# A change to a kernel

A Trainium2 kernel in raw Bass. Each change is traced through the code before it is run; then its result is given, and at the end why.

## The inputs

From the reference program:

~~~python
D_MODEL = 1024
BATCH = 1
SEQ = 1024
DEPTH = 1
DEC_BATCH = 8
DEC_SEQ = 1
PAST_LEN = 512
PAGE_SIZE = 128
HEAD_DIM = 64
DIL_GROUPS = ((128, 1), (512, 4), (2048, 16))
HEADS_PER_GROUP = 4
N_ATTN_HEADS = HEADS_PER_GROUP * len(DIL_GROUPS)
ATTN_W = N_ATTN_HEADS * HEAD_DIM
ATTN_OUT_W = HEADS_PER_GROUP * HEAD_DIM
STRIDE_STEPS = 128
CHUNK = 128
SG_GROUPS = 4
SG_GROUP_W = 128
SG_W = SG_GROUPS * SG_GROUP_W
D_FF = -(-8 * D_MODEL // (3 * 256)) * 256
IN_W = 3 * ATTN_W + 2 * SG_W + 2 * D_MODEL
EPS = 1e-6
SCALE = HEAD_DIM ** -0.5
NEG = -1e30
kernel_name = 'gated_dilated_attn_gmlp_decoder_step'
_drawn_inputs = setup_inputs
def setup_inputs(seed: int = 0) -> dict:
    key = jax.random.key(seed)
    ks = jax.random.split(key, 24)
    f32 = jnp.float32
    def nrm(k, shape, scale):
        return jax.random.normal(k, shape, f32) * scale
    def gain(k, shape):
        return 1.0 + 0.05 * jax.random.normal(k, shape, f32)
    cache_len = [min(w, PAST_LEN) for (w, _) in DIL_GROUPS]
    return {
        'x_prompt': nrm(ks[0], (BATCH, SEQ, D_MODEL), 1.0),
        'x_sample': nrm(ks[1], (DEC_BATCH, DEC_SEQ, D_MODEL), 1.0),
        'cache_win0': nrm(ks[2], (DEPTH, DEC_BATCH, cache_len[0], 2, HEADS_PER_GROUP, HEAD_DIM), 1.0),
        'cache_win1': nrm(ks[3], (DEPTH, DEC_BATCH, cache_len[1], 2, HEADS_PER_GROUP, HEAD_DIM), 1.0),
        'cache_win2': nrm(ks[4], (DEPTH, DEC_BATCH, cache_len[2], 2, HEADS_PER_GROUP, HEAD_DIM), 1.0),
        'g_mix_pre': gain(ks[5], (DEPTH, D_MODEL)),
        'g_mix_post': gain(ks[6], (DEPTH, D_MODEL)),
        'g_ffn_pre': gain(ks[7], (DEPTH, D_MODEL)),
        'g_ffn_post': gain(ks[8], (DEPTH, D_MODEL)),
        'w_in': nrm(ks[9], (DEPTH, D_MODEL, IN_W), D_MODEL ** -0.5),
        'ln_v_g': gain(ks[10], (DEPTH, SG_W)),
        'ln_v_b': nrm(ks[11], (DEPTH, SG_W), 0.02),
        'w_sg': nrm(ks[12], (DEPTH, SG_GROUPS, CHUNK, CHUNK), 0.5 * CHUNK ** -0.5),
        'b_sg': 1.0 + nrm(ks[13], (DEPTH, SG_GROUPS, CHUNK), 0.1),
        'w_proj_attn': nrm(ks[14], (DEPTH, ATTN_OUT_W, D_MODEL), ATTN_OUT_W ** -0.5),
        'w_proj_sg': nrm(ks[15], (DEPTH, SG_W, D_MODEL), SG_W ** -0.5),
        'w_out': nrm(ks[16], (DEPTH, D_MODEL, D_MODEL), D_MODEL ** -0.5),
        'w_gate': nrm(ks[17], (DEPTH, D_MODEL, D_FF), D_MODEL ** -0.5),
        'w_up': nrm(ks[18], (DEPTH, D_MODEL, D_FF), D_MODEL ** -0.5),
        'w_down': nrm(ks[19], (DEPTH, D_FF, D_MODEL), D_FF ** -0.5),
    }
def setup_inputs(seed=0):
    import zlib
    import numpy as np
    out = dict(_drawn_inputs(seed))
    spreads = {}
    factors = {'ln_v_b': 2.759}
    for name, (base, spread) in spreads.items():
        noise = np.random.default_rng([zlib.crc32(name.encode()), seed]).standard_normal(out[name].shape)
        drawn = base * np.exp(spread * noise) if base else spread * noise
        out[name] = __import__('jax').numpy.asarray(drawn.astype(out[name].dtype))
    for name, factor in factors.items():
        out[name] = (out[name] * factor).astype(out[name].dtype)
    return out
~~~

## The kernel

This version passes the check below. Parts that the changes do not touch are left out, as marked.

~~~python
from contextlib import ExitStack
import concourse.bass as bass
from concourse import mybir
ALU = mybir.AluOpType
ACT = mybir.ActivationFunctionType
F32 = mybir.dt.float32
F32R = mybir.dt.float32r
BF16 = mybir.dt.bfloat16
I32 = mybir.dt.int32
P = 128
D = 1024
KD = D // P
SEQ = 1024
NS = 8
NT = SEQ + NS
TG = NT // 3
HD = 64
SLOTS = 4
GROUPS = 3
AW = 768
# ... lines 21 to 27 left out
CKEYS = (128, 128, 32)
# ... lines 29 to 40 left out
FG = 4
# ... lines 42 to 50 left out
        self.eng, self.sem, self.n, self.term = eng, sem, 0, 0
# ... lines 52 to 63 left out
def build(nc, A, O):
    ctx = ExitStack()
    sem = lambda name: ctx.enter_context(nc.semaphore(name))
    base = (nc.sbuf_base + 31) // 32 * 32
    RB = KD * NT * 4
    R = [base + RB * i for i in range(5)]
    W = base + 5 * RB
    R4 = base + 4 * RB
    X = R4 + RB
    W = nc.sbuf_usable_end // 32 * 32 - 6 * 4096
    XEND = W
    def at(name, shape, dt, off):
        n = 4 if dt in (F32, F32R, I32) else 2
        for s in shape[1:]:
            n *= s
        assert off + n <= nc.sbuf_usable_end, (name, off, n)
        return nc.alloc_sbuf_tensor_at(name, shape, dt, offset=off), off + (n + 31) // 32 * 32
    with ctx:
# ... lines 82 to 84 left out
        h_hi, _ = at("h_hi", [P, KD, NT], F32R, R[0])
        h_lo, _ = at("h_lo", [P, KD, NT], F32R, R[1])
        xT, _ = at("xT", [P, KD, NT], F32, R[0])
        oa_hi, _o = at("oa_hi", [P, 2, NT], F32R, R[1])
        oa_lo, _o = at("oa_lo", [P, 2, NT], F32R, _o)
        pt, _o = at("pt", [P, 4, TG], F32, _o)
        f_hi, _ = at("f_hi", [P, KD, NT], F32R, R[1])
        mb, _ = at("mb", [P, KD, NT], F32, R[2])
        m_hi, _ = at("m_hi", [P, KD, NT], F32R, R[2])
        f_lo, _ = at("f_lo", [P, KD, NT], F32R, R[2])
        uv, _ = at("uv", [P, 8, NT], F32, R[3])
        ob_hi, _o = at("ob_hi", [P, 4, NT], F32R, R[3])
        ob_lo, _ = at("ob_lo", [P, 4, NT], F32R, _o)
        m_lo, _ = at("m_lo", [P, KD, NT], F32R, R[3])
        y2, _ = at("y2", [P, KD, NT], F32, R[3])
        g_pre, _o = at("g_pre", [P, D], F32, R[2])
        lnvg, _o = at("lnvg", [P, SGW], F32, _o)
        lnvb, _o = at("lnvb", [P, SGW], F32, _o)
        bsg, _o = at("bsg", [P, 4, P], F32, _o)
        wsg, _o = at("wsg", [P, 4, P], F32, _o)
        wsT, _o = at("wsT", [P, 4, P], F32, _o)
        vc, _o = at("vc", [P, 4, P], F32, _o)
        vt, _o = at("vt", [P, SGW], F32, _o)
        mixt, _o = at("mixt", [P, 4, P], F32, _o)
        w00, _o = at("w00", [NS, 8], F32, _o)
        vw, _o = at("vw", [NS, SGW], F32, _o)
        iot, _o = at("iot", [P, 256], I32, _o)
        iom, _o = at("iom", [P, 256], I32, _o)
        gpack, _o = at("gpack", [24, P], F32, _o)
        assert _o <= R[3]
        oaT, _o = at("oaT", [P, 2, NT], F32, R[3])
        pr, _o = at("pr", [P, 2, 1152], F32, _o)
        prT, _o = at("prT", [P, 9, P], F32, _o)
        qst, _o = at("qst", [P, 2, 2, GROUPS, P], F32, _o)
        otok, _o = at("otok", [P, 2, P], F32, _o)
        gt, _o = at("gt", [P, 2, TG], F32, _o)
        m_now, _o = at("m_now", [P, 4, P], BF16, _o)
        assert _o <= R[4]
        cv, _o = at("cv", [P, 24, 256], F32, R[3] + 2 * NT * 4)
        assert _o <= R[4]
        qk, _o = at("qk", [P, 6, NT], F32, R4)
        vtok, _o = at("vtok", [P, 25, P], F32, _o)
        kst, _ = at("kst", [P, 16, P], F32, _o)
        vT, VTO = at("vT", [P, GROUPS, NT], F32, _o)
        ga, _ = at("ga", [P, KD, NT], F32, R4)
        y1, _ = at("y1", [P, KD, NT], F32, R4)
        a_hi, _o = at("a_hi", [P, FG, NT], F32R, R4)
        a_lo, _ = at("a_lo", [P, FG, NT], F32R, _o)
        xin = [at(f"xin{i}", [P, D], F32, R4 + 4096 * i)[0] for i in range(8)]
        xins, _ = at("xins", [P, D], F32, X)
        m_main, _o = at("m_main", [P, 7, P], BF16, VTO)
        m_edge, _o = at("m_edge", [P, 32, 7], BF16, _o)
        m_far, _o = at("m_far", [P, 2, 256], BF16, _o)
        e_now, _o = at("e_now", [P, 32, 4], BF16, _o)
        ident, _o = at("ident", [P, P], F32, _o)
        ones, _o = at("ones", [P, P], F32, _o)
        gains, _o = at("gains", [P, 3, KD], F32, _o)
# ... lines 142 to 149 stand in the diff
        spT, _o = at("spT", [P, 6, 32], F32, _o)
# ... lines 151 to 156 stand in the diff
        xres, _ = at("xres", [P, D], F32, X)
        acc, _o = at("acc", [P, 3, TG], F32, X + 6 * TG * 4)
        diag, _o = at("diag", [P, 3, P], F32, _o)
        sq, _o = at("sq", [P, 2, TG], F32, _o)
        assert _o <= VTO, (_o, VTO)
        diag2, _ = at("diag2", [P, 3, P], F32, VTO)
        r2, _ = at("r2", [P, 3, TG], F32, X + 6 * TG * 4)
        yt, _ = at("yt", [P, 8, D], F32, R4)
        yts, _ = at("yts", [NS, D], F32, X)
        bank = [nc.alloc_psum_tensor(f"bank{i}", [P, 512], F32) for i in range(3)]
        psA = nc.alloc_psum_tensor("psA", [P, 512], F32)
        psB = nc.alloc_psum_tensor("psB", [P, 512], F32)
        psC = nc.alloc_psum_tensor("psC", [P, 512], F32)
        psT = [nc.alloc_psum_tensor(f"psT{i}", [P, 512], F32) for i in range(2)]
# ... lines 171 to 178 stand in the diff
        free = [sem(f"bank_free{i}") for i in range(3)]
        dve_s, act_s, pool_s = sem("dve_step"), sem("act_step"), sem("pool_step")
        x_in = [sem(f"x_landed{i}") for i in range(9)]
        gpre_in, small_in, gains_in = sem("g_pre_landed"), sem("small_landed"), sem("gains_landed")
        ident_s, masks_s, gains_t, gains_s = sem("ident_done"), sem("masks_done"), sem("gains_turned"), sem("gains_done")
        x_sq, x_v, x_sd, x_g, x_h, x_t, x_hi, x_lo = [sem("x_" + s) for s in (
            "squared", "var", "sd", "gained", "scaled", "turned", "hi", "lo")]
        uv_s = sem("uv_copied")
        tril_s, ws_t, ws_c = sem("w_sg_masked"), sem("w_sg_turned"), sem("w_sg_copied")
        ln_u, ln_v, ln_t, ln_var, ln_sd, ln_n, ln_mix, ln_o, ln_hi, ln_lo, ln_w, ln_wt = [sem("ln_" + s) for s in (
            "gelu_u", "gelu_v", "turned", "var", "sd", "normalised", "mixed", "gated", "hi", "lo", "weighted", "wturned")]
        sgv_out = sem("sg_v_stored")
        kv_t, kv_d = sem("kv_turned"), sem("kv_stored")
        kv_c = [sem("kv_copied_act"), sem("kv_copied_dve")]
# ... lines 193 to 202 stand in the diff
        xr_in = [sem(f"x_again{i}") for i in range(9)]
        xr_t = sem("x_again_turned")
        xr_c = [sem("x_again_copied_act"), sem("x_again_copied_dve")]
        y1_s, y1_q, y1_a = sem("y1_copied"), sem("y1_squared"), sem("y1_summed")
        n_s, n_v, n_sd, n_d, n_b = [[sem(f"norm{i}_{name}") for i in range(3)] for name in ("sum", "var", "sd", "diag", "spread")]
        r2_s = sem("norm1_copied")
        iota_s, far_s = sem("iota_done"), sem("m_far_started")
        x1_t, x1_s, x1_q, x1_a = sem("x1_term"), sem("x1_done"), sem("x1_squared"), sem("x1_summed")
        f_t, f_h, f_l = sem("f_scaled"), sem("f_hi"), sem("f_lo")
        ff_sg, ff_h, ff_l = sem("ff_silu"), sem("ff_hi"), sem("ff_lo")
        y2_q, y2_a = sem("y2_squared"), sem("y2_sq_summed")
        z_t, z_turn, z_out = sem("z_term"), sem("z_turned"), sem("z_stored")
        z_s = [sem("z_done_dve"), sem("z_done_pool")]
        z_c = [sem("z_copied_act"), sem("z_copied_dve")]
        block = ctx.enter_context(nc.Block())
        tgc = [slice(TG * t, TG * t + TG) for t in range(3)]
        NOFF = (0, P, TG - P)
# ... lines 220 to 223 left out
        def _(sp):
            w_in = A["w_in"][0]
            def load_w(u, par, src, kc):
                if not isinstance(u, int) or u >= 2:
                    sp.wait_ge(w_lo_s, u - 1)
                sp.dma_start(w_raw[par][:].rearrange("p (k c) -> p k c", k=kc), src).then_inc(w_in_s[par], 16)
            xp = A["x_prompt"][0].rearrange("(t p) d -> t p d", p=P)
            xs = A["x_sample"].rearrange("b s d -> (b s) d")
            for t in range(8):
                sp.dma_start(xin[t][:], xp[t]).then_inc(x_in[t], 16)
                if t == 0:
                    sp.dma_start(g_pre[:], A["g_mix_pre"][0:1, :].broadcast_to([P, D])).then_inc(gpre_in, 16)
                if t in (2, 3):
                    load_w(t - 2, t - 2, chunks(w_in, 0, 8, U_COL + P * (t - 2), P), 8)
            sp.dma_start(xins[0:NS, :], xs).then_inc(x_in[8], 16)
            for j, n in enumerate(("g_mix_post", "g_ffn_pre", "g_ffn_post")):
                sp.dma_start(gpack[8 * j:8 * j + 8, :], A[n][0].rearrange("(k p) -> k p", p=P)).then_inc(gains_in, 16)
            sp.dma_start(lnvg[:], A["ln_v_g"][0:1, :].broadcast_to([P, SGW])).then_inc(small_in, 16)
            sp.dma_start(lnvb[:], A["ln_v_b"][0:1, :].broadcast_to([P, SGW])).then_inc(small_in, 16)
            sp.dma_start(bsg[:].rearrange("p g t -> p (g t)"),
                         A["b_sg"].rearrange("l g t -> l (g t)").broadcast_to([P, SGW])).then_inc(small_in, 16)
            sp.dma_start(wsg[:], A["w_sg"][0].rearrange("g t s -> t g s")).then_inc(small_in, 16)
# ... lines 246 to 257 left out
            def store_kv(pair):
                sp.wait_ge(kv_c[0], 6 * (pair + 1))
                sp.wait_ge(kv_c[1], 5 * (pair + 1))
                for g, name in enumerate(("kv_prompt_g0", "kv_prompt_g1", "kv_prompt_g2")):
                    for kv in range(2):
                        dst = O[name][0, 0, :, kv, 2 * pair:2 * pair + 2, :].rearrange("s h d -> s (h d)")
                        src = vtok if kv else kst
                        for half in ((0, 1) if g == 2 else (1,)):
                            for r in range(4):
                                if kv:
# ... lines 268 to 270 left out
                                if g == 0:
                                    sp.dma_start(dst[r:P:4, :], src[96:128, tile, :]).then_inc(kv_d, 16)
                                else:
                                    first = 512 * half if g == 2 else 0
                                    sp.dma_start(dst[first + r:first + 512:4, :], src[:, tile, :]).then_inc(kv_d, 16)
            load_qkv(0)
            for i in range(4):
                u = U0["pb"] + i
                load_w(u, u % 2, chunks(A["w_proj_sg"][0], 0, 4, 256 * i, 256), 4)
                if i == 1:
                    sp.wait_ge(ln_n, 9)
                    sp.dma_start(O["sg_v_sample"][0, :, 0, :], vt[0:NS, :]).then_inc(sgv_out, 16)
# ... lines 283 to 285 left out
                load_w(u, u % 2, chunks(w_in, 0, 8, GB_COL + P * i, P), 8)
            load_qkv(1)
            for i in range(4):
                u = U0["gb1"] + i
                load_w(u, u % 2, chunks(w_in, 0, 8, GB_COL + P * (4 + i), P), 8)
                if i == 1:
# ... lines 292 to 302 stand in the diff
                load_w(u, u % 2, chunks(w_in, 0, 8, GA_COL + P * i, P), 8)
                if i == 1:
# ... lines 305 to 316 stand in the diff
            for i in range(2):
                u = U0["pa"] + i
                load_w(u, u % 2, chunks(A["w_proj_attn"][0], 0, 2, 512 * i, 512), 2)
            def x_again(t):
                rows, dst = (P, xre[t]) if t < 8 else (NS, xres)
                sp.dma_start(dst[0:rows, :], xp[t] if t < 8 else xs).then_inc(xr_in[t], 16)
            for i in range(8):
                u = U0["wo"] + i
                load_w(u, u % 2, chunks(A["w_out"][0], 0, 8, P * i, P), 8)
                if i == 1:
                    sp.wait_ge(m_l, 24)
# ... lines 328 to 331 left out
            with sp.Fori(0, ROUNDS) as i:
# ... lines 333 to 346 left out
            for q, t in enumerate(Z_ORDER):
                sp.wait_ge(z_c[0], min(2 * q + 2, q + 6))
                if q >= 5:
                    sp.wait_ge(z_c[1], q - 4)
                dst, src = (yp[t], yt[:, t, :]) if t < 8 else (O["y_sample"].rearrange("b s d -> (b s) d"), yts[:])
                sp.dma_start(dst, src).then_inc(z_out, 16)
            sp.wait_ge(z_out, 144)
            sp.wait_ge(kv_d, 16 * 64)
            sp.wait_ge(s_out, 48)
            sp.wait_ge(sgv_out, 16)
        @block.tensor
        def _(pe):
            mm = nc.tensor.matmul
            def turn(out, in_):
                k = in_.shape[0]
                return nc.tensor.transpose(out, in_, ident[0:k, 0:k])
# ... lines 363 to 366 left out
            def job(m, par, b, tg, kc, width, hi, lo, out=None, wait=True, aside=None):
                if wait:
                    pe.wait_ge(free[tg], m + 1)
# ... lines 370 to 385 left out
            def pair(U, M, hi, lo, after_pair, before=None, aside={}):
                for n in range(6):
# ... lines 388 to 392 left out
                    if n >= 3:
                        pe.wait_ge(free[(n - 3) // 2], M + (n - 3) % 2 + 2)
                    elif after_pair:
                        pe.wait_ge(free[(n + 3) // 2], M - 2 + (n + 3) % 2 + 2)
                    else:
                        pe.wait_ge(free[n], M + 1)
                    job(M + j, (U + j) % 2, 0, tg, 8, P, hi, lo, bank[n % 3], wait=False, aside=aside.get(n))
            def after_pair(M):
                return lambda tg: pe.wait_ge(free[(3 + tg) // 2], M + (3 + tg) % 2 + 2)
# ... lines 402 to 406 left out
            def first_pair(tg):
                for j in range(2):
# ... lines 409 to 412 left out
                    if n >= 3:
                        pe.wait_ge(free[(n - 3) // 2], (n - 3) % 2 + 2)
                    job(j, j, 0, tg, 8, P, h_hi, h_lo, bank[n % 3], wait=False)
            for t in range(9):
                src, rows = (xin[t], P) if t < 8 else (xins, NS)
# ... lines 418 to 427 left out
            turn(psC[:, 0:24], gpack[:, :]).then_inc(gains_t, 1)
            pe.wait_ge(tril_s, 4)
            for g in range(4):
                ins = turn(psT[0][:, P * g:P * g + P], wsg[:, g, :])
            ins.then_inc(ws_t, 1)
            for tg in range(3):
                pe.wait_ge(free[tg], 3)
# ... lines 435 to 437 left out
            def kv_turns(pair):
                for tg in range(3):
                    pe.wait_ge(free[tg], M0[f"qkv{pair}"] + 10)
                n = 0
                tiles = []
                for g in range(GROUPS):
                    tiles += [vT[:, g, 512 * hh + r:512 * hh + 512:4] for hh in range(2) for r in range(4)]
                    if g == 0:
                        tiles.append(vT[:, 0, 384:512])
                lots = [tiles[4 * a:4 * a + 4] for a in range(7)]
                keys = [qk[:, 3 + g, 256 * r + 128:256 * r + 256] for g in range(2) for r in range(4)]
# ... lines 449 to 459 stand in the diff
                pe.wait_ge(ln_v, c + 1)
                if c == 0:
                    pe.wait_ge(ws_c, 1)
                for g in range(4):
                    ins = turn(psT[0][0:n, P * g:P * g + P], vc[:, g, 0:n])
                ins.then_inc(ln_t, 1)
            def ln_mixing(c):
                if c == 0:
                    pe.wait_ge(ws_c, 1)
                if c < 8:
                    pe.wait_ge(ln_n, c + 1)
                    if c:
                        pe.wait_ge(ln_o, c)
                    for g in range(4):
                        ins = mm(psA[:, P * g:P * g + P], vt[:, P * g:P * g + P], wsT[:, g, :], start=True, stop=True)
                else:
                    pe.wait_ge(ln_w, 1)
                    pe.wait_ge(ln_o, 8)
                    for g in range(4):
                        ins = turn(psA[:, P * g:P * g + NS], vw[:, P * g:P * g + P])
# ... lines 480 to 493 left out
            def attention(pair, U, M):
                def scores(i, n):
                    r, hh, e = 2 * i + n // 4, n // 2 % 2, n % 2
                    N, T = 16 * pair + 8 * i + n, 8 * pair + 4 * i + n // 2
# ... lines 498 to 524 left out
                def pv(i, n):
                    r, hh, e = 2 * i + n // 4, n // 2 % 2, n % 2
                    N = 16 * pair + 8 * i + n
# ... lines 528 to 540 left out
                def oturn(i, t):
# ... lines 542 to 544 left out
                    turn(psO[:, 384:512], otok[:, t % 2, :]).then_inc(at_ot, 1)
                def gates(i, n):
                    for c in gate_chunks(n):
                        q, k = c // KD, c % KD
                        if k == 0:
                            if q % 3 == 0:
                                pe.wait_ge(w_lo_s, U + 2 * i + q // 3 + 1)
                            pe.wait_ge(free[q % 3], M + 2 * i + q // 3 + 1)
                            pe.wait_ge(free[(q - 2) % 3], M + 2 * i + (q - 2) // 3 + 2)
# ... lines 554 to 557 left out
                pe.wait_ge(kv_c[0], 6 * (pair + 1))
                pe.wait_ge(kv_c[1], 5 * (pair + 1))
                pe.wait_ge(free[2], M + 1)
                with pe.Fori(0, 2) as i:
                    scores(i, 0)
                    gates(i, 0)
                    for n in range(1, 9):
                        if n < 8:
                            scores(i, n)
# ... lines 567 to 572 left out
                pe.wait_ge(at_oc, 8 * pair + 9)
                for tg in range(3):
                    pe.wait_ge(free[tg], M + 5)
            attention(0, U0["gb0"], M0["gb0"])
            for j in range(9):
                u = U0["qkv1"] + j
# ... lines 579 to 632 stand in the diff
                    for g in range(GROUPS):
                        ins = turn(psC[0:32, 288 + 8 * g:296 + 8 * g], sst[0:NS, 1, 32 * g:32 * g + 32])
                    ins.then_inc(s_rows, 1)
                elif j == 7 and tg == 0:
                    pe.wait_ge(s_pn, 1)
                    turn(psA[:, 0:32], ssr[:, 0:128])
                    turn(psA[:, 32:64], ssr[:, 128:256])
                    turn(psA[0:32, 64:96], ssr[:, 256:288])
                    for g in range(GROUPS):
                        ins = turn(psA[0:NS, 96 + 32 * g:128 + 32 * g], ssr[:, 288 + 8 * g:296 + 8 * g])
                    ins.then_inc(s_pt, 1)
                elif j == 7 and tg == 1:
                    pe.wait_ge(s_ptc, 3)
                    pe.wait_ge(sv_in, 16 * 24)
                    first = True
                    for g in range(GROUPS):
                        for p in range(2):
                            out = psB[:, 16 * p:16 * p + 16].rearrange("k (n e) -> k n e", e=2)
                            w = spT[0:NS, 3 + g, :].rearrange("k (n s) -> k n s", s=4)[:, :, 2 * p:2 * p + 2]
                            mm(out, svt[:, g, 1, P * p:P * p + P], w, start=first, stop=False, skip_group_check=True)
                            first = False
                    for kk in range(24):
                        n, g = kk // 3, kk % 3
                        ck = CKEYS[g]
                        for p in range(2):
                            ins = mm(psB[:, 16 * p + 2 * n:16 * p + 2 * n + 2], cv[0:ck, kk, P * p:P * p + P],
                                     spT[0:ck, g, 4 * n + 2 * p:4 * n + 2 * p + 2], start=False,
                                     stop=(kk == 23 and p == 1), skip_group_check=True)
                    ins.then_inc(s_pv, 1)
# ... lines 662 to 664 left out
            for j in range(2):
                u = U0["pa"] + j
                unit(u, M0["pa"] + 4 * j, u % 2, 2, oa_hi, oa_lo, before=lambda tg: pe.wait_ge(oa_s, tg + 1))
            def x_turn(t):
                src, rows = (xre[t], P) if t < 8 else (xres, NS)
# ... lines 670 to 676 left out
            for j in range(WT):
# ... lines 678 to 681 left out
                unit(u, M0["wo"] + j, u % 2, 8, m_hi, m_lo, after=after,
                     before=(lambda tg: pe.wait_ge(m_l, 21 + tg + 1)) if j == 0 else None)
# ... lines 684 to 714 left out
            def ffn_round(i):
                first = isinstance(i, int)
# ... lines 717 to 720 left out
                for j in range(2 if first else 0, 2 * FG):
                    unit(U0["ffn"] + 12 * i + j, M0["ffn"] + 16 * i + j, j % 2, 8, f_hi, f_lo,
                         before=after_pair(M0["ffn"]) if first and j == 2 else None)
                for j in range(4):
                    unit(U0["ffn"] + 12 * i + 8 + j, M0["ffn"] + 16 * i + 8 + 2 * j, j % 2, 4, a_hi, a_lo,
                         before=(lambda tg: pe.wait_ge(ff_l, 12 * i + 9 + tg + 3)) if j == 0 else None)
# ... lines 727 to 750 left out
            def z_turn_tile(q, ks=range(KD)):
                t = Z_ORDER[q]
                rows = P if t < 8 else NS
# ... lines 754 to 772 left out
        def by4(ps, n=P):
            return ps[:, :].rearrange("p (k n) -> p k n", k=4)[:, :, 0:n]
        @block.scalar
        def _(act):
            fn = nc.scalar.activation
            act.sem_inc(at_c0, 1)
            act.sem_inc(at_oc, 1)
            def split(u, par, m_used):
# ... lines 781 to 783 left out
                fn(w_hi[par][:], w_raw[par][:], ACT.Copy).then_inc(w_hi_s, 1)
            def split_in(u0, per, i, j, m_used):
                u = u0 + j + 2
                par = u % 2
                if isinstance(i, int):
                    u += per * i
                    if u < UNITS:
                        split(u, par, m_used)
                    return
                act.wait_ge(w_in_s[par], 16 * (u // 2 + 1) + 8 * per * i)
                act.wait_ge(full[2], m_used)
                fn(w_hi[par][:], w_raw[par][:], ACT.Copy).then_inc(w_hi_s, 1)
            def square(t):
                src, rows = (xin[t], P) if t < 8 else (xins, NS)
                act.wait_ge(x_in[t], 16)
                if t >= 6:
                    act.wait_ge(x_sq, t - 5)
                fn(uv[0:rows, 2 + t % 6, 0:D], src[0:rows, :], ACT.Square, accum_out=stat[0:rows, t:t + 1]).then_inc(x_sq, 1)
            def x_high(t):
                n = P if t < 8 else NS
# ... lines 804 to 811 stand in the diff
            for t in range(9):
                if 0 < t < 8:
                    square(t + 1)
                rows = P if t < 8 else NS
                act.wait_ge(x_v, t + 1)
                fn(stat[0:rows, 18 + t:19 + t], stat[0:rows, 9 + t:10 + t], ACT.Sqrt).then_inc(x_sd, 1)
                if t == 0:
                    square(1)
                if t:
                    x_high(t - 1)
                if t == 1:
                    split(0, 0, None)
                if t == 2:
                    split(1, 1, None)
# ... lines 826 to 838 stand in the diff
                        act.wait_ge(full[tg], 2 * i + j + 1)
                        fn(uv[:, 2 * i + j, tgc[tg]], bank[tg][:, 0:TG], ACT.Copy).then_inc(free[tg], 1)
                    split_in(0, 2, i, j, 2 * i + j + 1)
            def qkv_copy(pair, j, tg):
                act.wait_ge(full[tg], M0[f"qkv{pair}"] + j + 1)
                src = bank[tg][:, 0:TG]
                n = TG // 4 if tg < 2 else (SEQ - 2 * TG) // 4
                last = []
                if j < 6:
                    out = qk[:, j, 0:SEQ].rearrange("p (r i) -> p r i", r=4)[:, :, TG // 4 * tg:TG // 4 * tg + n]
                    a = fn(out, src[:, 0:4 * n].rearrange("p (i r) -> p r i", r=4), ACT.Copy)
                else:
                    a = fn(vT[:, j - 6, TG * tg:TG * tg + 4 * n], src[:, 0:4 * n], ACT.Copy)
                if tg == 2:
                    a.then_inc(act_s, 1)
                    a = fn(sqkv[:, pair, j, :], src[:, 4 * n:TG], ACT.Copy)
                    act.wait_ge(act_s, 9 * pair + j + 1)
                a.then_inc(free[tg], 1)
            def kv_copy(pair):
                for a in range(0, 11, 2):
# ... lines 859 to 865 stand in the diff
                if c:
                    act.wait_ge(ln_t, c)
                fn(vc[:, :, 0:n], uv[:, 4:8, cols], ACT.Gelu_apprx_tanh).then_inc(ln_v, 1)
                fn(uv[:, 0:4, cols], uv[:, 0:4, cols], ACT.Gelu_apprx_tanh).then_inc(ln_u, 1)
            for tg in range(3):
                act.wait_ge(free[tg], M0["qkv0"] + 1)
            gelus(0)
            for j in range(9):
                n = P if j < 8 else NS
                rows = n
                qkv_copy(0, j, 0)
                act.wait_ge(ln_var, j + 1)
                fn(stat[0:rows, 40:41], stat[0:rows, 39:40], ACT.Sqrt).then_inc(ln_sd, 1)
                qkv_copy(0, j, 1)
                qkv_copy(0, j, 2)
                act.wait_ge(ln_o, j + 1)
                fn(ob_hi[:, :, P * j:P * j + n], mixt[:, :, 0:n], ACT.Copy).then_inc(ln_hi, 1)
                if j < 8:
                    gelus(j + 1)
                split_in(U0["qkv0"], 0, 0, j, M0["qkv0"] + j + 1)
            kv_copy(0)
            act.wait_ge(sgv_out, 16)
            with act.Fori(0, 2) as i:
                for j in range(2):
                    for b in range(2):
                        for tg in range(3):
                            m = 4 * i + 2 * j + b
                            act.wait_ge(full[tg], M0["pb"] + m + 1)
                            fn(mb[:, m, tgc[tg]], bank[tg][:, 0:TG], ACT.Copy, scale=0.5).then_inc(free[tg], 1)
                    split_in(U0["pb"], 2, i, j, M0["pb"] + 4 * i + 2 * j + 2)
            def attention(pair, U, M):
# ... lines 897 to 901 left out
                def copy0(i, n):
                    N = 16 * pair + 8 * i + n
                    act.wait_ge(at_t0, N + 1)
                    act.wait_ge(at_pv, N + 1)
                    fn(prT[:, 0:4, :], by4(psT[0]), ACT.Copy).then_inc(at_c0, 1)
                def ocopy(i, t):
# ... lines 908 to 910 left out
                    fn(out[:, t % 2, bass.ds(2 * i + t // 2, 1), :].rearrange("p o i -> p (o i)"), psO[:, 384:512],
                       ACT.Copy).then_inc(at_oc, 1)
                def gate(i, q):
# ... lines 914 to 916 left out
                    fn(gt[:, q % 2, :], gbank[q % 2][:, 0:TG], ACT.Tanh, scale=0.5).then_inc(free[q % 3], 1)
# ... lines 918 to 1049 left out
            for q, t in enumerate(Z_ORDER):
                dst, rows = (yt[:, t, :], P) if t < 8 else (yts[:], NS)
                act.wait_ge(z_turn, q + 1)
                for a in range(2 if q < 5 else 1):
                    fn(dst[:, 512 * a:512 * a + 512], psZ[q][a][0:rows, :], ACT.Copy).then_inc(z_c[0], 1)
        @block.vector
        def _(dve):
            v = nc.vector
            st = Steps(dve, dve_s)
            for tg in range(3):
                dve.sem_inc(free[tg], 1)
# ... lines 1061 to 1081 left out
            for t in range(9):
                src, rows = (xin[t], P) if t < 8 else (xins, NS)
                dve.wait_ge(x_sq, t + 1)
                v.tensor_scalar(stat[0:rows, 9 + t:10 + t], stat[0:rows, t:t + 1], 1.0 / D, EPS, ALU.mult, ALU.add
                                ).then_inc(x_v, 1)
                dve.wait_ge(x_sd, t + 1)
                st.link(v.reciprocal(stat[0:rows, 27 + t:28 + t], stat[0:rows, 18 + t:19 + t]))
                dve.wait_ge(x_g, t + 1)
                v.tensor_scalar(src[0:rows, :], src[0:rows, :], stat[0:rows, 27 + t:28 + t], None, ALU.mult).then_inc(x_h, 1)
# ... lines 1091 to 1097 left out
            v.tensor_scalar(m_far[:, 1, :], iom[:], 0.0, NEG, ALU.is_gt, ALU.mult).then_inc(far_s, 1)
            with dve.Fori(0, 4) as i:
                for j in range(2):
                    lo_in(0, 2, i, j)
            def kv_copy(pair):
                if pair:
                    dve.wait_ge(kv_d, 16 * 32)
# ... lines 1105 to 1111 stand in the diff
                dve.wait_ge(ln_t, c + 1)
                st.link(v.bn_stats(stat[0:n, 30:36], psT[0][0:n, :]))
                st.link(v.bn_aggr(stat[0:n, 36:38], stat[0:n, 30:36]))
                v.tensor_scalar(stat[0:n, 39:40], stat[0:n, 37:38], EPS, None, ALU.add).then_inc(ln_var, 1)
                dve.wait_ge(ln_sd, c + 1)
# ... lines 1117 to 1119 left out
                st.link(v.tensor_scalar(vt[0:n, :], psT[0][0:n, :], stat[0:n, 36:37], stat[0:n, 41:42], ALU.subtract, ALU.mult))
                st.link(v.tensor_tensor(vt[0:n, :], vt[0:n, :], lnvg[0:n, :], ALU.mult))
                v.tensor_tensor(vt[0:n, :], vt[0:n, :], lnvb[0:n, :], ALU.add).then_inc(ln_n, 1)
                dve.wait_ge(ln_n, c + 1)
                if c == 8:
                    for g in range(4):
                        st.link(v.tensor_scalar(vw[:, P * g:P * g + P], vt[0:NS, P * g:P * g + P], w00[:, g:g + 1],
                                                w00[:, 4 + g:5 + g], ALU.mult, ALU.add))
# ... lines 1128 to 1131 left out
                if c < 8:
                    st.link(v.tensor_tensor(mixt[:], by4(psA), bsg[:], ALU.add))
                    v.tensor_tensor(mixt[:], mixt[:], uv[:, 0:4, cols], ALU.mult).then_inc(ln_o, 1)
                else:
                    v.tensor_tensor(mixt[:, :, 0:n], by4(psA, n), uv[:, 0:4, cols], ALU.mult).then_inc(ln_o, 1)
# ... lines 1137 to 1146 left out
            def attention(pair, U, M):
                def maxima(i, n):
                    r, hh = 2 * i + n // 4, n // 2 % 2
                    N, s_ = 16 * pair + 8 * i + n, n % 2
# ... lines 1151 to 1170 left out
                    v.tensor_scalar(stat[:, 48 + s_:49 + s_], mx[0], mx[1], -SCALE, ALU.max, ALU.mult).then_inc(at_m, 1)
# ... lines 1172 to 1180 left out
                def gated(i, q):
                    G = 12 * pair + 6 * i + q
                    part = mb[:, bass.ds(4 * pair + 2 * i + q // 3, 1), tgc[q % 3]].rearrange("p o t -> p (o t)")
                    dve.wait_ge(free[q % 3], M + 2 * i + q // 3 + 2)
                    v.scalar_tensor_tensor(part, gt[:, q % 2, :], 1.0, part, ALU.add, ALU.mult).then_inc(at_gu, 1)
                    if q % 3 == 2:
                        lo_in(U, 2, i, q // 3)
                def outputs(i, n):
                    N, T = 16 * pair + 8 * i + n, 8 * pair + 4 * i + n // 2
# ... lines 1190 to 1214 left out
            st.link(v.memset(qz[:], 0.0))
            for p in range(2):
                for e in range(2):
                    hd = slice(HD * e, HD * e + HD)
                    st.link(v.tensor_copy(qz[hd, p, :, :, e], sqkv[hd, p, 0:3, :]))
            dve.sem_inc(s_qz, 1)
# ... lines 1221 to 1241 stand in the diff
                    st.link(v.tensor_copy(ssr[:, 0:288], psC[0:32, 0:288]))
                    st.link(v.tensor_tensor(ssr[:, 288:312], psC[0:32, 288:312], smask[:].rearrange("p g n -> p (g n)"), ALU.add))
                    st.link(v.reduce_max(stat[0:32, 55:56], ssr[:, 0:312], mybir.AxisListType.X))
                    v.tensor_scalar(stat[0:32, 53:54], stat[0:32, 55:56], -SCALE, None, ALU.mult).then_inc(s_ssr, 1)
                    dve.wait_ge(s_exp, 1)
                    st.link(v.reciprocal(stat[0:32, 56:57], stat[0:32, 54:55]))
                    v.tensor_scalar(ssr[:, 0:312], ssr[:, 0:312], stat[0:32, 56:57], None, ALU.mult).then_inc(s_pn, 1)
                if j == 7:
                    dve.wait_ge(s_pt, 1)
                    v.tensor_copy(spT[:, 0:2, :].rearrange("p g n -> p (g n)"), psA[:, 0:64]).then_inc(s_ptc, 1)
                    v.tensor_copy(spT[0:32, 2, :], psA[0:32, 64:96]).then_inc(s_ptc, 1)
                    v.tensor_copy(spT[0:NS, 3:6, :].rearrange("p g n -> p (g n)"), psA[0:NS, 96:192]).then_inc(s_ptc, 1)
                lo_in(U0["ga"], 0, 0, j)
            dve.wait_ge(s_pv, 1)
            for e in range(2):
                hd = slice(HD * e, HD * e + HD)
                v.tensor_copy(oaT[hd, :, SEQ:NT], psB[hd, 0:32].rearrange("d (p n e) -> d p n e", p=2, e=2)[:, :, :, e]
                              ).then_inc(s_oa, 1)
            for tg in range(3):
# ... lines 1261 to 1275 stand in the diff
                n = P if t < 8 else NS
                dve.wait_ge(xr_t, t + 1)
                v.tensor_copy(xT[:, 4:8, P * t:P * t + n], by4(psT[1], n)).then_inc(xr_c[1], 1)
            dve.wait_ge(gains_s, 1)
            for j in range(WT):
                for tg in range(3):
# ... lines 1282 to 1286 left out
            def head(phase, tg):
                ps = (psT[0] if phase == 0 else psC)[:, 0:3]
                var = cols[phase][0]
                dve.wait_ge(n_s[phase], tg + 1)
                if phase == 2:
                    st.link(v.tensor_tensor(var, ps, r2c[tg], ALU.mult))
                    st.link(v.tensor_tensor(var, var, r2c[tg], ALU.mult))
                    ps = var
                v.tensor_scalar(var, ps, 1.0 / D, EPS, ALU.mult, ALU.add).then_inc(n_v[phase], 1)
            def tail(phase, tg):
# ... lines 1297 to 1300 left out
                elif phase == 2:
# ... lines 1302 to 1308 left out
            def apply(tg, at_step={}):
                dve.wait_ge(n_b[0], tg + 1)
                for m in range(KD + 2):
                    k = 8 * tg + m
                    if m < KD:
                        if k >= 3:
                            dve.wait_ge(x1_a, k - 2)
                        v.scalar_tensor_tensor(nt_[:, k % 3, :], y1[:, m, tgc[tg]], gains[:, 0, m:m + 1],
                                               psR[tg % 2][:, 0:TG], ALU.mult, ALU.mult).then_inc(x1_t, 1)
                    if m in at_step:
                        at_step[m]()
                    if m >= 2:
# ... lines 1321 to 1324 left out
                        else:
                            dve.wait_ge(x1_a, k)
                            v.tensor_tensor(acc[:, tg, :], acc[:, tg, :], nt_[:, k % 3, :], ALU.add).then_inc(x1_a, 1)
# ... lines 1328 to 1366 left out
            def ffn_round(i):
                first = isinstance(i, int)
# ... lines 1369 to 1420 left out
            for q in range(5, 9):
                t = Z_ORDER[q]
                dst, rows = (yt[:, t, :], P) if t < 8 else (yts[:], NS)
# ... lines 1424 to 1426 left out
        def _(pool):
# ... lines 1428 to 1434 left out
            for t in range(9):
                src, rows = (xin[t], P) if t < 8 else (xins, NS)
# ... lines 1437 to 1457 left out
            def queries(pair):
# ... lines 1459 to 1555 left out
def kernel(**inputs):
# ... lines 1557 to 1565 left out
    for name, shape in _OUTS:
        O[name] = nc.dram_tensor(f"out_{name}", shape, F32, kind="ExternalOutput").ap()
# ... lines 1568 to 1570 left out
~~~

## The check

Each version is built for the chip and then run in the instruction-level simulator with its race detector on. The run must end, and the outputs must be finite and agree with the reference within bounds. A version can fail by a data race, a semaphore race, a deadlock, NaN or inf, wrong values, a read of memory that it has not written, or a refusal by the build. The simulator fills memory that was never written with NaN and refuses most reads of bytes that still belong to an earlier tile. The race detector takes semaphore waits and drains, with what follows from them, as order. Queue order serves between TensorE's matmuls and transposes, except in the row-tile case below; on another engine it does not order a compute instruction's write after an earlier compute instruction's read, whatever the distance. It also counts as data races, when nothing orders them, two engines on one PSUM bank and 32-partition quadrant, reads included; two matmuls from different row tiles of one tiling mode into one bank and quadrant; and two Pool instructions in which different Q7 cores both read or both write the same 16 partitions, the cores being counted from each operand's start partition. A wait on an engine's compute instruction covers its earlier compute instructions. Most reads of SBUF or PSUM bytes last written under another tensor's name are refused, padding included.

## Change 1, to the kernel above

~~~diff
--- before.py
+++ after.py
@@ -142,8 +142,9 @@
         sqkv, _o = at("sqkv", [P, 2, 9, NS], F32, _o)
         stat, _o = at("stat", [P, 64], F32, _o)
         assert _o <= XEND, (_o, XEND)
-        kraw, _o = at("kraw", [P, 4, 256], F32, X)
-        kcT, _o = at("kcT", [P, 2, 256], F32, _o)
+        kraw, _o = at("kraw", [P, 2, 256], F32, X)
+        qb, _o = at("qb", [P, 2, 256], F32, _o)
+        kq, _o = at("kq", [P, 2, 256], F32, _o)
         qz, _o = at("qz", [P, 2, 3, NS, 2], F32, _o)
         sst, _o = at("sst", [P, 2, 96], F32, _o)
         ssr, _o = at("ssr", [32, 320], F32, _o)
@@ -151,6 +152,7 @@
         smask, _o = at("smask", [32, 3, NS], F32, _o)
         svt, _o = at("svt", [NS, 3, 2, 256], F32, _o)
         assert _o <= VTO, (_o, VTO)
+        qtok, _ = at("qtok", [NS, GROUPS, 256], F32, VTO)
         nt_, _o = at("nt_", [P, 3, TG], F32, X)
         sg, _ = at("sg", [P, NT], F32, _o)
         xre = [at(f"xre{i}", [P, D], F32, R[1] + 4096 * i)[0] for i in range(8)]
@@ -171,8 +173,10 @@
         psR = [psA, psB]
         Z_ORDER = (3, 4, 0, 1, 2, 5, 6, 7, 8)
         psZ = [psT, bank[0:2], psT, bank[0:2], psT, bank[0:2], [bank[2], psB], [psC, psT[0]], [psT[1], psA]]
+        psK = psT + psR
         psX = [psT, psR]
         gbank, psO = bank[0:2], bank[2]
+        q_rows = nc.dram_tensor("q_rows", (NS, AW), F32).ap()
         w_in_s = [sem(f"w_landed{i}") for i in range(2)]
         w_hi_s, w_lo_s = sem("w_hi_done"), sem("w_lo_done")
         full = [sem(f"bank_full{i}") for i in range(3)]
@@ -193,10 +197,11 @@
         at_q, at_s, at_m, at_p, at_t0, at_t1, at_c0, at_c1, at_pv, at_o, at_ot, at_oc, at_g, at_gu = [sem("at_" + s) for s in (
             "query", "scores", "max", "probs", "turned0", "turned1", "copied0", "copied1", "pv", "otok", "oturned",
             "ocopied", "tanh", "gated")]
-        sk_in = [sem(f"k_cache_landed{i}") for i in range(4)]
+        q_out = sem("s_query_stored")
+        sk_in, sq_in = [[sem(f"{name}{i}") for i in range(2)] for name in ("k_cache_landed", "s_query_landed")]
         sv_in = sem("v_cache_landed")
-        s_qz, s_kt, s_kc, s_sc, s_self, s_sst, s_rows, s_ssr, s_exp, s_pn, s_pt, s_ptc, s_pv, s_oa, s_nt, s_nc, s_out = [
-            sem("s_" + s) for s in ("queries", "k_turned", "k_copied", "scores", "self", "scores_out", "rows", "rows_out",
+        s_qz, s_kq, s_sc, s_self, s_sst, s_rows, s_ssr, s_exp, s_pn, s_pt, s_ptc, s_pv, s_oa, s_nt, s_nc, s_out = [
+            sem("s_" + s) for s in ("queries", "k_times_q", "scores", "self", "scores_out", "rows", "rows_out",
                                     "exp", "probs", "probs_turned", "probs_out", "pv", "o_out", "new_turned", "new_out",
                                     "new_stored")]
         oa_h, oa_s, m_t, m_h, m_l, ga_s = sem("oa_hi"), sem("oa_lo"), sem("m_sum"), sem("m_hi"), sem("m_lo"), sem("ga_tanh")
@@ -292,11 +297,12 @@
                     store_kv(1)
             def load_k(kk):
                 n, g = kk // 3, kk % 3
-                ck, first = CKEYS[g], 0
+                ck = CKEYS[g]
                 rows = A[f"cache_win{g}"][0, n].rearrange("(s r) k h d -> s r k (h d)", r=DIL[g])[:, 0]
-                if kk >= 4:
-                    sp.wait_ge(s_kt, kk - 3)
-                sp.dma_start(kraw[0:ck, kk % 4, :], rows[:, 0, :]).then_inc(sk_in[kk % 4], 16)
+                if kk >= 2:
+                    sp.wait_ge(s_kq, kk - 1)
+                sp.dma_start(kraw[0:ck, kk % 2, :], rows[:, 0, :]).then_inc(sk_in[kk % 2], 16)
+                sp.dma_start(qb[0:ck, kk % 2, :], q_rows[n:n + 1, 256 * g:256 * g + 256].broadcast_to([ck, 256])).then_inc(sq_in[kk % 2], 16)
                 sp.dma_start(cv[0:ck, kk, :], rows[:, 1, :]).then_inc(sv_in, 16)
             for i in range(8):
                 u = U0["ga"] + i
@@ -305,12 +311,12 @@
                     sp.wait_ge(at_oc, 17)
                     sp.wait_ge(at_gu, 26)
                     sp.wait_ge(kv_d, 16 * 64)
-                    for kk in range(8):
+                    sp.wait_ge(s_nc, 5)
+                    sp.dma_start(q_rows, qtok[:].rearrange("b g c -> b (g c)")).then_inc(q_out, 16)
+                    sp.wait_ge(q_out, 16)
+                if 1 <= i < 7:
+                    for kk in range(4 * i - 4, 4 * i):
                         load_k(kk)
-                elif 1 < i < 6:
-                    for kk in range(4 * i, 4 * i + 4):
-                        load_k(kk)
-            sp.wait_ge(s_nc, 3)
             for g in range(GROUPS):
                 sp.dma_start(O[f"kv_sample_g{g}"][0, :, 0].rearrange("b k h d -> b (k h d)"),
                              svt[:, g].rearrange("b k c -> b (k c)")).then_inc(s_out, 16)
@@ -449,11 +455,12 @@
                 keys += [qk[:, 5, 256 * r + 128 * hh:256 * r + 128 * hh + 128] for hh in range(2) for r in range(4)]
                 lots += [keys[4 * a:4 * a + 4] for a in range(4)]
                 for a, lot in enumerate(lots):
-                    before = (6 if a % 2 == 0 else 5) * pair + a // 2
-                    if before:
-                        pe.wait_ge(kv_c[a % 2], before)
+                    if a == 2 and pair == 0:
+                        pe.wait_ge(ln_o, 9)
+                    if a >= 4:
+                        pe.wait_ge(kv_c[a % 2], (6 if a % 2 == 0 else 5) * pair + a // 2 - 1)
                     for b, src in enumerate(lot):
-                        ins = turn(psT[a % 2][:, P * b:P * b + P], src)
+                        ins = turn(psK[a % 4][:, P * b:P * b + P], src)
                     ins.then_inc(kv_t, 1)
             def ln_turn(c):
                 n = P if c < 8 else NS
@@ -579,54 +586,27 @@
                 unit(u, M0["qkv1"] + j, u % 2, 8, h_hi, h_lo)
             kv_turns(1)
             attention(1, U0["gb1"], M0["gb1"])
-            def k_turn(kk):
-                ck = CKEYS[kk % 3]
-                pe.wait_ge(sk_in[kk % 4], 16 * (kk // 4 + 1))
-                if kk >= 2:
-                    pe.wait_ge(s_kc, kk - 1)
-                for p in range(2):
-                    ins = turn(psT[kk % 2][:, ck * p:ck * p + ck], kraw[0:ck, kk % 4, P * p:P * p + P])
-                ins.then_inc(s_kt, 1)
-            def k_scores(kk):
-                n, g = kk // 3, kk % 3
-                ck = CKEYS[g]
-                pe.wait_ge(s_kc, kk + 1)
-                if kk == 0:
-                    pe.wait_ge(s_qz, 1)
-                for p in range(2):
-                    c = 32 * g + 4 * n + 2 * p
-                    ins = mm(psA[0:ck, c:c + 2], kcT[:, kk % 2, ck * p:ck * p + ck], qz[:, p, g, n, :], start=True, stop=True)
-                ins.then_inc(s_sc, 1)
             def sample_step(j, tg):
                 if j == 0 and tg == 0:
                     for g in range(GROUPS):
-                        for kv in range(2):
-                            for p in range(2):
+                        for p in range(2):
+                            for kv in range(2):
                                 c = 256 * kv + P * p
-                                ins = turn([psA, psB, psC][g][0:NS, c:c + P], sqkv[:, p, 3 + 3 * kv + g, :])
+                                turn([psA, psB, psC][g][0:NS, c:c + P], sqkv[:, p, 3 + 3 * kv + g, :])
+                            c = 256 * (g % 2) + P * p
+                            ins = turn(psT[g // 2][0:NS, c:c + P], sqkv[:, p, g, :])
                     ins.then_inc(s_nt, 1)
-                if j < 6:
-                    if tg == 0:
-                        k_turn(4 * j)
-                        k_turn(4 * j + 1)
-                    elif tg == 1:
-                        if j == 0:
-                            pe.wait_ge(s_nc, 3)
-                        k_scores(4 * j)
-                        k_scores(4 * j + 1)
-                        k_turn(4 * j + 2)
-                        k_turn(4 * j + 3)
-                    else:
-                        k_scores(4 * j + 2)
-                        k_scores(4 * j + 3)
                 elif j == 6 and tg == 0:
+                    pe.wait_ge(s_nc, 5)
+                    pe.wait_ge(s_qz, 1)
                     for g in range(GROUPS):
                         for p in range(2):
                             out = psB[0:NS, 32 * g:32 * g + 32].rearrange("k (n s) -> k n s", s=4)[:, :, 2 * p:2 * p + 2]
                             ins = mm(out, sqkv[:, p, 3 + g, :], qz[:, p, g], start=True, stop=True)
                     ins.then_inc(s_self, 1)
                 elif j == 6 and tg == 1:
-                    pe.wait_ge(s_sst, 3)
+                    pe.wait_ge(s_sst, 1)
+                    pe.wait_ge(s_sc, 24)
                     turn(psC[0:32, 0:128], sst[:, 0, 0:32])
                     turn(psC[0:32, 128:256], sst[:, 0, 32:64])
                     turn(psC[0:32, 256:288], sst[0:32, 0, 64:96])
@@ -804,8 +784,8 @@
                 act.wait_ge(x_t, t + 1)
                 for a in range(2):
                     fn(h_hi[:, 4 * a:4 * a + 4, P * t:P * t + n], by4(psX[t % 2][a], n), ACT.Copy).then_inc(x_hi, 1)
-            def first_copies(tg):
-                for j in range(2):
+            def first_copies(tg, js=(0, 1)):
+                for j in js:
                     act.wait_ge(full[tg], j + 1)
                     fn(uv[:, j, tgc[tg]], bank[(2 * tg + j) % 3][:, 0:TG], ACT.Copy).then_inc(free[tg], 1)
             square(0)
@@ -826,13 +806,14 @@
                 if t in (5, 8):
                     first_copies(t // 3 - 1)
             x_high(8)
+            first_copies(2, [0])
+            split_in(0, 2, 0, 0, 1)
+            first_copies(2, [1])
+            split_in(0, 2, 0, 1, 2)
             act.wait_ge(gains_t, 1)
             fn(gains[:, :, :].rearrange("p a k -> p (a k)"), psC[:, 0:24], ACT.Copy).then_inc(gains_s, 1)
             act.wait_ge(ws_t, 1)
             fn(wsT[:, :, :].rearrange("p g t -> p (g t)"), psT[0][:, :], ACT.Copy).then_inc(ws_c, 1)
-            first_copies(2)
-            split_in(0, 2, 0, 0, 1)
-            split_in(0, 2, 0, 1, 2)
             with act.Fori(1, 4) as i:
                 for j in range(2):
                     for tg in range(3):
@@ -859,7 +840,7 @@
                     act.wait_ge(kv_t, 11 * pair + a + 1)
                     n = 1 if a == 6 else 4
                     out = vtok[:, 4 * a:4 * a + n] if a < 7 else kst[:, 4 * (a - 7):4 * (a - 7) + 4]
-                    fn(out, by4(psT[0])[:, 0:n], ACT.Copy).then_inc(kv_c[0], 1)
+                    fn(out, by4(psK[a % 4])[:, 0:n], ACT.Copy).then_inc(kv_c[0], 1)
             def gelus(c):
                 n = P if c < 8 else NS
                 cols = slice(P * c, P * c + n)
@@ -1105,7 +1086,7 @@
                 for a in range(1, 11, 2):
                     dve.wait_ge(kv_t, 11 * pair + a + 1)
                     out = vtok[:, 4 * a:4 * a + 4] if a < 7 else kst[:, 4 * (a - 7):4 * (a - 7) + 4]
-                    v.tensor_copy(out, by4(psT[1])).then_inc(kv_c[1], 1)
+                    v.tensor_copy(out, by4(psK[a % 4])).then_inc(kv_c[1], 1)
             dve.wait_ge(small_in, 96)
             for c in range(9):
                 n = P if c < 8 else NS
@@ -1221,21 +1202,26 @@
             dve.wait_ge(s_nt, 1)
             for g in range(GROUPS):
                 v.tensor_copy(svt[:, g].rearrange("b k c -> b (k c)"), [psA, psB, psC][g][0:NS, :]).then_inc(s_nc, 1)
-            def k_copy(kk):
-                ck = CKEYS[kk % 3]
-                dve.wait_ge(s_kt, kk + 1)
+            v.tensor_copy(qtok[:, 0:2, :].rearrange("b g c -> b (g c)"), psT[0][0:NS, :]).then_inc(s_nc, 1)
+            v.tensor_copy(qtok[:, 2, :], psT[1][0:NS, 0:256]).then_inc(s_nc, 1)
+            def k_scores(kk):
+                n, g = kk // 3, kk % 3
+                ck = CKEYS[g]
+                dve.wait_ge(sk_in[kk % 2], 16 * (kk // 2 + 1))
+                dve.wait_ge(sq_in[kk % 2], 16 * (kk // 2 + 1))
                 if kk >= 2:
                     dve.wait_ge(s_sc, kk - 1)
-                v.tensor_copy(kcT[:, kk % 2, 0:2 * ck], psT[kk % 2][:, 0:2 * ck]).then_inc(s_kc, 1)
+                v.tensor_tensor(kq[0:ck, kk % 2, :], kraw[0:ck, kk % 2, :], qb[0:ck, kk % 2, :], ALU.mult).then_inc(s_kq, 1)
+                dve.wait_ge(s_kq, kk + 1)
+                v.tensor_reduce(sst[0:ck, 0, 32 * g + 4 * n:32 * g + 4 * n + 4],
+                                kq[0:ck, kk % 2, :].rearrange("p (s d) -> p s d", d=HD), mybir.AxisListType.X, ALU.add
+                                ).then_inc(s_sc, 1)
             for j in range(8):
                 if j < 6:
                     for kk in range(4 * j, 4 * j + 4):
-                        k_copy(kk)
+                        k_scores(kk)
                 if j == 6:
-                    dve.wait_ge(s_sc, 24)
                     dve.wait_ge(s_self, 1)
-                    v.tensor_copy(sst[:, 0, 0:64], psA[:, 0:64]).then_inc(s_sst, 1)
-                    v.tensor_copy(sst[0:32, 0, 64:96], psA[0:32, 64:96]).then_inc(s_sst, 1)
                     v.tensor_copy(sst[0:NS, 1, :], psB[0:NS, 0:96]).then_inc(s_sst, 1)
                     dve.wait_ge(s_rows, 1)
                     dve.wait_ge(masks_s, 2)
@@ -1261,15 +1247,21 @@
                 dve.wait_ge(oa_h, tg + 1)
                 v.tensor_tensor(oa_lo[:, :, tgc[tg]], oaT[:, :, tgc[tg]], oa_hi[:, :, tgc[tg]].bitcast(F32), ALU.subtract
                                 ).then_inc(oa_s, 1)
-            for k in range(24):
+            def merge_product(k):
                 m, tg = k // 3, k % 3
-                a, b = pt[:, 2 * (k % 2), :], pt[:, 2 * (k % 2) + 1, :]
                 dve.wait_ge(full[tg], M0["pa"] + m + 1)
                 if k >= 2:
                     dve.wait_ge(m_l, k - 1)
-                v.scalar_tensor_tensor(a, ga[:, m, tgc[tg]], 1.0, bank[tg][:, 0:TG], ALU.add, ALU.mult).then_inc(free[tg], 1)
+                v.scalar_tensor_tensor(pt[:, 2 * (k % 2), :], ga[:, m, tgc[tg]], 1.0, bank[tg][:, 0:TG], ALU.add, ALU.mult
+                                       ).then_inc(free[tg], 1)
+            merge_product(0)
+            for k in range(24):
+                m, tg = k // 3, k % 3
+                if k < 23:
+                    merge_product(k + 1)
                 dve.wait_ge(free[tg], M0["pa"] + m + 2)
-                v.scalar_tensor_tensor(b, a, 0.5, mb[:, m, tgc[tg]], ALU.mult, ALU.add).then_inc(m_t, 1)
+                v.scalar_tensor_tensor(pt[:, 2 * (k % 2) + 1, :], pt[:, 2 * (k % 2), :], 0.5, mb[:, m, tgc[tg]], ALU.mult, ALU.add
+                                       ).then_inc(m_t, 1)
                 if k % 12 == 11:
                     lo_in(U0["pa"], 0, 0, k // 12)
             def x_copy(t):
~~~

### Trace

1. Hunks in order.
   - SBUF: `kraw` goes from 4 slots to 2, `kcT` goes, `qb` and `kq` arrive, and `qtok` sits at `VTO`.
   - `psK = psT + psR`. DRAM scratch `q_rows` is [8, 768].
   - Semaphores: `q_out`, two `sq_in` and `s_kq` arrive, and `sk_in` goes from 4 to 2. `s_kt` and `s_kc` go.
   - SP: `load_k` gains a broadcast of the query, and its schedule over `i` changes.
   - PE: `kv_turns` uses four banks. `k_turn` and `k_scores` go. Query turns go to `psT`. Waits at j = 6 change.
   - ACT: `first_copies(2)` is split and moved ahead of the gains and `wsT` copies. `kv_copy` reads `psK`.
   - DVE: `kv_copy` reads `psK`, `qtok` is copied, `k_scores` becomes multiply and reduce, and the merge is pipelined by one.

2. Space. Old `kraw` (4096) plus `kcT` (2048) is 6144 bytes. New `kraw`, `qb` and `kq` are 2048 each, also 6144. So `qz`, `sst`, `ssr`, `spT`, `smask` and `svt` keep their offsets.

3. Does `qtok` overrun something live? It takes 3*256*4 = 3072 bytes from `VTO`. `m_main` is 1792, `m_edge` 448 and `m_far` 1024, ending at 3264, so `e_now` and `ident` are untouched. The masks' readers lie in unprinted parts of attention. PE ends `attention(1, ...)` with `pe.wait_ge(at_oc, 8 * pair + 9)`, which is 17. Each `ocopy` follows `at_ot`, which follows the output tokens, so the score, probability and output work is behind that wait. `s_nt` comes later on PE, and DVE writes `qtok` after `dve.wait_ge(s_nt, 1)`. `diag2` at the same address comes long after `q_out`, which SP waits on. Every byte the store reads, rows 0 to 7, is written under `qtok`.

4. Query turns. g = 0 fills `psT[0]` columns 0–255, g = 1 columns 256–511 and g = 2 `psT[1]` columns 0–255. Each fits a 2 KiB bank. `sqkv[:, p, g, :]` holds two heads, so c = 256*(g%2) + 128p gives head order 0..3, matching the cache's `(h d)`. `s_nt` is on the last turn and covers the earlier ones. `s_nc` gets 3 + 2 = 5 increments, and both new waits ask for 5.

5. Is the removed `sp.wait_ge(s_nc, 3)` before the `kv_sample` stores missed? SP waited for 5 at i = 1. PE's old `s_nc` wait at j = 0 guarded `psA`. Now j = 6 waits for 5 before `psB`, and the later `psC` and `psA` writes follow it. `s_qz` is waited on at j = 6 before `qz` is read. These are closed.

6. DRAM round trip. The store increments `q_out`, SP waits for 16, and only then issues the broadcasts. The Trainium skill's DMA page says two DMAs on one queue are unordered and the completion semaphore is the ordering; that wait supplies it.

7. Ring of two. kk = 0 and 1 issue free. kk = 2 waits `s_kq >= 1` (multiply 0 done), kk = 13 waits for 12 (multiply 11), and kk = 23 for 22 (multiply 21). Thus `kraw` and `qb` slots are free when refilled. Each landing semaphore has one DMA in flight, since multiply kk first waited for 16*(kk//2+1); at kk = 23 that is 192, twelve loads. `kq`: multiply kk waits `s_sc >= kk-1`, so reduce kk-2 is done. The reduce waits `s_kq >= kk+1`, needed because the Vector page says DRAIN does not make a same-engine read after write safe.

8. Operands: [ck, 256] fp32, both inputs starting at partition 0, so no quadrant mismatch. The reduce takes [ck, 4, 64] to [ck, 4] along the free axis. Columns 32g+4n+s equal the old 32g+4n+2p+e with s = 2p+e. Groups 0 and 1 write 128 rows, group 2 writes 32, and the turns read exactly those. PE waits `s_sc` 24 and `s_sst` 1, the single remaining increment.

9. Can SP and DVE block each other?
   - At i = 1, `load_w` of ga 1 precedes the new waits. `s_nc` needs only PE's `sample_step(0, 0)` in ga 0, whose weights are already loaded.
   - kk 2 and 3 need multiplies 0 and 1, which need only landed data.
   - At i = 2, kk = 6 needs multiply 4, which is behind `lo_in` j = 0, meaning unit ga 2; that load was issued earlier at i = 2.
   - At i = 6, kk = 22 needs multiply 20, behind `lo_in` j = 4, unit ga 6, loaded at the top of i = 6. ga 7 is needed only at DVE's j = 5 end, after multiply 23; SP needs multiply 21 to get past kk = 23.
   - The V loads total 24, so PE's `16 * 24` is reached. No cycle appears.

10. `cv`, `kraw` and `qb` still follow `at_oc` 17, `at_gu` 26 and `kv_d`. `sst` is now written from j = 0, earlier than before; its bytes overlap `kst` and `vT`. The reduce is behind `sq_in`, whose DMA follows SP's `kv_d` wait of 16*64, so the stores have finished.

11. `kv_turns` over four banks. a = 4 waits `kv_c[0] >= 6*pair + 1`, the copy of lot 0. a = 5 waits `kv_c[1] >= 5*pair + 1`, lot 1. a = 10 waits for 6*pair + 4, the copy of lot 6. Each is the previous user of that bank. In pair 0, `psA` was last read by the gating op, and `pe.wait_ge(ln_o, 9)` closes it. `psB` last held x tile 7, whose conversion feeds the projections already done. In pair 1, attention 0 waited for pair 0's copies and `at_oc` 9, so all four banks are free. Attention's own `kv_c` waits, 6 and 5 per pair, protect scores in `psR`.

12. ACT reorder. Does `first_copies(2, [0])` need anything behind `gains_t`? PE's job n = 4 needs `free[0] >= 3` and n = 5 needs `free[1] >= 2`; both come from the earlier `first_copies(0)` and `(1)`. The call of `first_pair(2)` is unprinted, but PE's `free[tg] >= 3` loop after the `wsg` turns requires these copies, and no call is printed between. `split_in(..., 1)` asks `full[2] >= 1`, the first unit's last job, so `w_hi[0]` is free. Unit 2's raw load waits for unit 0's low part, already used by that job. The `wsT` copy still precedes `ws_c`, which PE waits on before reusing `psT[0]`.

13. Merge pipeline. Product k+1 writes slot 2*((k+1)%2), last read by the sum of k-1, and waits `m_l >= k`, which follows `m_t` of that sum. At k = 0 product 1 touches a fresh slot. At k = 1 product 2 waits `m_l >= 1`, from sum 0 already issued. At k = 22 product 23 waits `m_l >= 22`, from sum 21. The sum's output slot is freed by the `m_l >= k-1` wait in product k.

14. Does product 12, now ahead of `lo_in` at k = 11, deadlock? It needs pa 1's first job, whose weights predate this and whose bank is freed by product 9. It does not need the unit which that `lo_in` prepares. `free[tg] >= M0["pa"] + m + 2` still names product k's own increment.

15. Weighing. No fault is found in the printed lines. The riskiest new access is the `q_rows` round trip with the two-slot `qb` broadcast, closed by `sp.wait_ge(q_out, 16)` and `sp.wait_ge(s_kq, kk - 1)`. The remaining doubt is the unprinted mask readers under `qtok` and the builder's defaults for `dram_tensor` and `tensor_reduce`. The forecast is a pass.

Verdict before the run: it passes the check (chance of passing: 84 in 100).

### Result

The version passed the check.

## Why change 1 passed

A near version failed with a data race:

~~~text
PsumBankConflict: PSUM bank conflict (core 0): DVE READ(psA) and the earlier PE WRITE(psA) both use PSUM bank 3, partitions 0-31, and nothing orders them: the earlier instruction is PE instruction #1385 and engine DVE is only synchronized with PE instructions through #1373.
Prior Instruction I-1829 :  PE Matmult out=[dt.float32@psA_set+384:[[512, 128], [1, 128]]] in=[dt.float32@ident_113_set:[[128, 128], [1, 128]], dt.float32@vT_95_set+1034:[[3096, 128], [4, 128]]] start_tensor_calc=True stop_tensor_calc=True is_transpose=True tile_size=(128, 128) tile_position=(0, 0)  update:S[kv_turned]++1
[cut]
~~~

From that version to this one:

~~~diff
--- before.py
+++ after.py
@@ -456,4 +456,6 @@
                 lots += [keys[4 * a:4 * a + 4] for a in range(4)]
                 for a, lot in enumerate(lots):
+                    if a == 2 and pair == 0:
+                        pe.wait_ge(ln_o, 9)
                     if a >= 4:
                         pe.wait_ge(kv_c[a % 2], (6 if a % 2 == 0 else 5) * pair + a // 2 - 1)
~~~

The change gives `kv_turns` four banks through `psK = psT + psR`, so lot 2 now writes `psA`. The kernel before the change turned only into `psT[a % 2]` there, so these turns never touched `psA`.

In pair 0, `psA` still holds the layer norm's last mixing result, which DVE reads in `v.tensor_tensor(mixt[:, :, 0:n], by4(psA, n), uv[:, 0:4, cols], ALU.mult).then_inc(ln_o, 1)`. `ln_o` rises once per chunk, so `pe.wait_ge(ln_o, 9)` before lot 2 puts that read first. From a = 4 on, `kv_c` orders the reuse of all four banks. Pair 1 needs no such wait, because attention 0 has already waited for pair 0's copies and ends on `pe.wait_ge(at_oc, 8 * pair + 9)`, which comes after its own use of the banks.

The near version differs by that wait alone. Its message names a PE transpose into `psA_set+384` from `vT_95_set+1034`, updating `kv_turned`. With `NT` = 1032 that source is g = 1, r = 2, and column 384 is b = 3: the last turn of lot 2. The DVE instruction is cut; it is likely the chunk-8 gating op. PE #1385 lies twelve past #1373, which fits lots 0 to 2 of four turns each.

The rule, in the message and the PSUM page, is that two engines on one bank and quadrant must be ordered. The page adds that the chip raises `PSUM_COLLISION`; a chip run was not run.

The trace in hindsight. The forecast was right. Step 11 decided it: it took `psA` as last read by the gating op and closed that with `pe.wait_ge(ln_o, 9)`, the very line the near version lacks. Recounted, a = 10 waits for 6*pair + 4, which is lot 6.

Step 15 named the `q_rows` round trip as riskiest, while the near run shows the bank reuse was the exposed place. Step 3 rested partly on unprinted mask readers, and step 12 on the unprinted call of `first_pair(2)`. The pass settles both for the simulator, along with the doubt about `dram_tensor` and `tensor_reduce`.

To carry over. When a ring of PSUM banks is widened onto banks another phase used, check for each added bank that the first write waits on that bank's last reader on the other engine, not only that later laps wait on the ring's own copies.
